# A change to a kernel

A Trainium2 kernel in raw Bass. Each change is traced through the code before it is run; then its result is given, and at the end why.

## The inputs

From the reference program:

~~~python
D_MODEL = 1024
BATCH = 1
SEQ = 1024
DEPTH = 1
DEC_BATCH = 8
DEC_SEQ = 1
PAST_LEN = 1024
PAGE_SIZE = 128
A_HEADS = 4
A_DK = 128
A_DV = 128
A_WIDTH = A_HEADS * A_DK
A_CHUNK = 64
B_WIDTH = 512
B_BLOCKS = 8
B_BW = B_WIDTH // B_BLOCKS
CONV_W = 4
LRU_C = 8.0
C_HEADS = 8
C_KV_HEADS = 2
C_GROUP = C_HEADS // C_KV_HEADS
C_DH = 64
C_WIDTH = C_HEADS * C_DH
CMP_LEN = 32
CMP_STRIDE = 16
SLC_BLK = 64
SLC_TOPN = 16
WINDOW = 512
Q_BLK = 128
SLC_QBLK = 32
ROPE_THETA = 10000.0
ATT_SCALE = C_DH ** -0.5
N_BRANCH = 3
BR_WIDTH = 512
C_KV_COLS = 6 * C_KV_HEADS * C_DH
IN_SIZES = (A_WIDTH, A_WIDTH, A_WIDTH, A_WIDTH, B_WIDTH, B_WIDTH, C_WIDTH, C_KV_COLS, 3 * C_HEADS, C_WIDTH, N_BRANCH * D_MODEL)
N_IN = sum(IN_SIZES)
ALPHA = (2 * DEPTH) ** 0.25
BETA = (8 * DEPTH) ** -0.25
LN_EPS = 1e-5
NEG_INF = -1e30
FORCED_SCORE = 1e9
kernel_name = 'hybrid_hgrn2_rglru_nsa_decoder_step'
~~~

The reference program's inputs, by name, type and shape:

~~~text
x_prompt: float32 [1, 1024, 1024]
x_sample: float32 [8, 1, 1024]
c_prompt: float32 [1, 1024]
c_sample: float32 [8, 1024]
cache_nsa_kv: float32 [1, 80, 128, 4, 2, 64]
page_table: int32 [8, 8]
state_win_kv: float32 [1, 8, 512, 2, 2, 64]
state_hgrn: float32 [1, 8, 4, 128, 128]
state_rglru: float32 [1, 8, 512]
state_conv: float32 [1, 8, 3, 512]
ada_w: float32 [1, 1024, 3072]
ada_b: float32 [1, 3072]
w_in: float32 [1, 1024, 7960]
a_lb: float32 [1, 512]
a_norm_g: float32 [1, 512]
b_conv_w: float32 [1, 4, 512]
b_conv_b: float32 [1, 512]
b_gate_a_w: float32 [1, 8, 64, 64]
b_gate_a_b: float32 [1, 512]
b_gate_x_w: float32 [1, 8, 64, 64]
b_gate_x_b: float32 [1, 512]
b_lambda: float32 [1, 512]
c_cmp_pos: float32 [1, 2, 32, 64]
c_cmp_w1: float32 [1, 2, 2048, 64]
c_cmp_w2: float32 [1, 2, 64, 64]
w_branch: float32 [1, 3, 512, 1024]
w_out: float32 [1, 1024, 1024]
ln_g: float32 [1, 1024]
ln_b: float32 [1, 1024]
~~~

## The kernel

This version passes the check below. Parts that the changes do not touch are left out, as marked.

~~~python
import concourse.bass as bass
from concourse import mybir
F32 = mybir.dt.float32
F32R = mybir.dt.float32r
BF16 = mybir.dt.bfloat16
I32 = mybir.dt.int32
ALU = mybir.AluOpType
ACT = mybir.ActivationFunctionType
AX = mybir.AxisListType.X
MUL, ADD, SUB, MAX, MIN = ALU.mult, ALU.add, ALU.subtract, ALU.max, ALU.min
P = 128
D = 1024
KT = D // P
NS = 8
T = 1024
NT = T // P
TC = NS + T
CH = TC // 3
W = 512
# ... lines 20 to 31 left out
LEVELS = [64, 32, 16, 8, 4, 2, 1]
ND = 6
XR = 128 * 2
BASE = 16512
END = (229368 - BASE) // 4
O_H = 0
O_G = O_H + 2 * KT * TC
O_CS = O_G + 1272
# ... lines 40 to 81 left out
GE8, GE64, GHM, GGM, GG8, GRV, GEPS, GIO, GRP, GN = 128, 192, 200, 208, 210, 218, 219, 220, 236, 368
class Ring:
    def __init__(self, nc, ctx, name, slots):
        self.full = ctx.enter_context(nc.semaphore(name + "_full"))
        self.free = ctx.enter_context(nc.semaphore(name + "_free"))
        self.p, self.c = 0, 0
        self.p0, self.c0 = 0, 0
# ... lines 89 to 92 left out
        self.c0, self.cslots = self.c, slots
# ... lines 94 to 98 left out
    def take(self, eng):
        self.c += 1
        eng.wait_ge(self.full, self.c)
        return (self.c - self.c0 - 1) % self.cslots
class Steps:
    def __init__(self, eng, own):
        self.eng, self.own, self.n = eng, own, {}
    def fire(self, ins, sem):
        ins.then_inc(sem, 1)
        self.n[sem.name] = self.n.get(sem.name, 0) + 1
        return self.n[sem.name]
    def mark(self, sem):
        self.eng.sem_inc(sem, 1)
        self.n[sem.name] = self.n.get(sem.name, 0) + 1
    def __call__(self, ins, sem=None):
        sem = sem or self.own
        self.eng.wait_ge(sem, self.fire(ins, sem))
def w_units():
    u = [("cq0", [(C0, 256)], 2), ("cq1", [(C0 + 256, 256)], 2), ("cg", [(CCG, P)], 2),
         ("cmp", [(CKV, 256)], 2), ("slc", [(CKV + 256, 256)], 2), ("win", [(CKV + 512, 256)], 2),
# ... lines 119 to 125 stand in the diff
        for dp in range(4):
            u.append(("mg", [(CMG + n * D + 256 * dp, 256)], 2))
            u.append(("br%d" % n, [(256 * dp, 256)], 1))
    for q in range(4):
        u.append(("out", [(256 * q, 256)], 2))
    return u
UNITS = w_units()
U_CZ, U_A, U_B, U_M, U_O = 6, 8, 16, 20, 44
def attention_units():
    u = []
    for t in range(NT):
        u.append((0, t, 0, 0, 0, 4))
        for k in (1, 2):
            for hh in range(4):
# ... lines 140 to 143 left out
AU = attention_units()
# ... lines 145 to 154 left out
def layer_program(nc, ctx, a, o):
    def sb(name, off, shape, dt=F32, parts=P):
        n = 1
        for x in shape:
            n *= x
        size = n * (2 if dt == BF16 else 4)
        assert 4 * off + size <= 4 * END, (name, off, size)
        t = nc.alloc_sbuf_tensor_at(name, [parts] + list(shape), dt, offset=BASE + 4 * off)
        return t[tuple([slice(None)] * (len(shape) + 1))]
    def sem(name):
        return ctx.enter_context(nc.semaphore(name))
    ps = ctx.enter_context(nc.psum_tensor("ps", [P, 8, 512], F32))
    H = [sb("h_hi", O_H, [KT, TC], F32R), sb("h_lo", O_H + KT * TC, [KT, TC], F32R)]
    Hf = [x.bitcast(F32) for x in H]
    G = sb("const_g", O_G, [GN])
    ID = G[:, 0:128]
    o_ = O_G + GN
    MOD = sb("mod", o_, [24, 9]); o_ += 216
    PRM = sb("prm", o_, [60]); o_ += 64
    CST = sb("cst", o_, [4, 32]); o_ += 128
# ... lines 175 to 180 left out
    LN = sb("ln", o_, [32]); o_ += 32
# ... lines 182 to 191 left out
    def wslot(u):
        if u < U_O:
            return WS[u % 2]
        return (WS + WX)[u - U_O]
# ... lines 196 to 199 left out
    o_ = O_F + 18432
# ... lines 201 to 211 left out
    QT = sb("qt", O_F + 16128, [4, T])
    o_ = O_F + 20224
    QTOK = sb("qtok", o_, [512])
# ... lines 215 to 227 left out
    TO = sb("to", O_W + 5632, [2, 512])
    W1S = sb("w1s", O_W + 6144, [2, 16, HD])
    o_ = O_F
    PG = sb("pg", o_, [2, 8, 256]); o_ += 4096
    PGC = sb("pgc", o_, [2, 4, 512]); o_ += 4096
# ... lines 233 to 239 left out
    o_ = O_F + 20224
# ... lines 241 to 252 left out
    o_ = O_F + 14864
# ... lines 254 to 258 left out
    YF = sb("yf", O_F, [4, TC])
    SGZ = sb("sgz", O_F + 4128, [2, 512])
    YTK = sb("ytk", O_F + 5152, [2, 512])
    o_ = O_F + 6176
    CGX = sb("cgx", o_, [24], parts=64)
    GX = sb("gx", o_ + 24, [3], parts=64)
    CZX = sb("czx", o_ + 32, [512], parts=64)
    CZ1 = sb("cz1", o_ + 544, [64], parts=64)
    CZ2 = sb("cz2", o_ + 608, [64], parts=64)
    OSB = sb("osb", o_ + 672, [3, 64], parts=64)
    YSM = sb("ysm", o_ + 864, [512], parts=64)
    o_ = O_F
    LM = sb("lm", o_, [8, P], BF16); o_ += 512
    RM = sb("rm", o_, [T], BF16); o_ += 512
# ... lines 273 to 290 stand in the diff
    OT = sb("ot", O_CS + 1024, [TC])
    ATT = sb("att", O_CS + 2056, [2, P])
    YH = [sb("y_hi", O_F, [4, TC], F32R), sb("y_lo", O_F + 4 * TC, [4, TC], F32R)]
    o_ = O_F + 8 * TC
    BXP = sb("bxp", o_, [2, 8 + 3 + T]); o_ += 2 * 1040
    BZ = sb("bz", o_, [2, TC]); o_ += 2 * TC
    BU = sb("bu", o_, [2, TC]); o_ += 2 * TC
    BR = sb("br", o_, [TC]); o_ += TC
    BI = sb("bi", o_, [TC]); o_ += TC
    BA = sb("ba", o_, [TC]); o_ += TC
    BT = sb("bt", o_, [TC]); o_ += TC
    BHS = sb("bhs", o_, [TC]); o_ += TC
# ... lines 303 to 307 left out
    o_ = O_F + 16 * TC
    SGM = sb("sgm", O_CS, [2, TC])
    TMM = sb("tmm", o_, [CH]); o_ += CH
    YST = sb("yst", o_, [TC * 2]); o_ += 2 * TC
# ... lines 312 to 321 left out
    scratch = [nc.dram_tensor("y_spill%d" % n, [P, 4, TC], F32, kind="Internal").ap() for n in range(2)]
    win = a["w_in"][0]
    const_g, const_c, const_a = a["const_g"], a["const_c"], a["const_a"]
    ld = {n: sem("ld_" + n) for n in ("g", "x", "cc", "w1", "lng", "sts", "yst")}
# ... lines 326 to 332 left out
    spilled = sem("spilled")
# ... lines 334 to 340 left out
    def e(name):
        if name not in ev:
            ev[name] = sem(name)
        return ev[name]
# ... lines 345 to 358 left out
    pq = ring("pq", 2)
    pf = ring("pf", 2)
# ... lines 361 to 368 left out
    def yc_transposes(pe, t):
        pe.wait_ge(e("yc_tok"), t)
        b = tz.acquire(pe)
        for i in range(4):
            last = nc.tensor.transpose(ps[:, 4 + b, P * i:P * i + P], YTK[:, (t - 1) % 2, P * i:P * i + P], ID)
        last.then_inc(tz.full, 1)
    def yc_out(act, st, t):
# ... lines 376 to 383 stand in the diff
        total = [0]
        def out_dma(dst, src):
            sp.dma_start(dst, src).then_inc(outs, 16)
            total[0] += 16
        for k, src in ((0, a["c_sample"]), (8, a["c_prompt"])):
            sp.dma_start(C9[k:k + src.shape[0], :], src).then_inc(ld["g"], 16)
        sp.dma_start(G, const_g).then_inc(ld["g"], 16)
        r = 0
        for n in ("ada_b", "a_norm_g", "b_conv_w", "b_conv_b", "b_gate_a_b", "b_gate_x_b", "b_lambda"):
            src = a[n]
            src = (src[0] if len(src.shape) == 2 else src[0].rearrange("w c -> (w c)")).rearrange("(j p) -> j p", p=P)
            sp.dma_start(PRMR[r:r + src.shape[0], :], src).then_inc(ld["g"], 16)
            r += src.shape[0]
# ... lines 397 to 402 left out
        xv = a["x_prompt"][0].rearrange("(t p) d -> p t d", p=P)
        for i in range(8):
# ... lines 405 to 407 left out
            sp.dma_start(XIN[:, i], xv[:, i]).then_inc(ld["x"], 16)
        half = [0]
        def load_half(u, hf):
# ... lines 411 to 416 left out
            for col, w in runs:
                if name.startswith("br"):
                    src = a["w_branch"][0, int(name[2])].rearrange("(k p) n -> p k n", p=P)[:, :, col:col + w]
                elif name == "out":
                    src = a["w_out"][0].rearrange("(k p) n -> p k n", p=P)[:, 4 * hf:4 * hf + 4, col:col + w]
                else:
                    src = win.rearrange("(k p) n -> p k n", p=P)[:, 4 * hf:4 * hf + 4, col:col + w]
                sp.dma_start(RAW[:, n % 3, :, c:c + w], src).then_inc(raw_in[n % 3], 16)
# ... lines 425 to 430 left out
        sp.wait_ge(act3.full, 16)
# ... lines 432 to 434 left out
        sp.dma_start(CC, const_c).then_inc(ld["cc"], 16)
# ... lines 436 to 457 left out
        sp.dma_start(KP[0:1, :], a["page_table"].rearrange("b (o n) -> o (b n)", o=1)).then_inc(ld["cc"], 16)
# ... lines 459 to 465 left out
        sp.wait_ge(ld["cc"], 32)
# ... lines 467 to 469 left out
        for b in range(NS):
# ... lines 471 to 475 left out
            for j in range(8):
                rows = page(j)
                hp = slice(64 * (j % 2), 64 * (j % 2) + 64)
                for par in range(2):
                    dst = PGC[hp, b % 2, j // 2, :].rearrange("q (x par d) -> q par x d", x=4, par=2)[:, par]
                    src = rows.rearrange("o (q par) c -> q par (o c)", par=2)[:, par, 0:256].rearrange("q (x d) -> q x d", x=4)
                    sp.dma_start(dst, src).then_inc(pgc_in[b % 2], 16)
# ... lines 483 to 498 left out
            out_dma(win_s[b, 0:511, :], swin[b, 1:512, :])
        load_unit(U_A)
        load_half(U_A + 1, 0)
        sp.wait_ge(e("yc_done"), 1)
        sp.dma_start(scratch[0], YF).then_inc(spilled, 16)
        sp.dma_start(CA, const_a).then_inc(ld["cc"], 16)
# ... lines 505 to 511 stand in the diff
            sp.wait_ge(spilled, 16 * (h + 2))
            sp.sem_inc(e("a_free"), 1)
            if h < 3:
                sp.dma_start(STS, a["state_hgrn"][0, :, h + 1].rearrange("b k v -> k b v")).then_inc(ld["sts"], 16)
        sp.dma_start(STS, a["state_hgrn"][0, :, 0].rearrange("b k v -> k b v")).then_inc(ld["sts"], 16)
        for h in range(1, 4):
# ... lines 518 to 546 left out
        for m in range(3):
            def y_in(hf):
# ... lines 549 to 553 left out
                sp.dma_start(YST, scratch[2 - m][:, 2 * hf:2 * hf + 2].rearrange("p c t -> p (c t)")).then_inc(ld["yst"], 16)
# ... lines 555 to 567 left out
        for t in range(9):
            if t >= 3:
                sp.wait_ge(e("x_used"), t - 2)
            if t:
                sp.dma_start(XRL[:, t % 3], xv[:, t - 1]).then_inc(adw_in[t % 3], 16)
# ... lines 573 to 582 left out
    def _(pool):
        st = Steps(pool, own["pool"])
# ... lines 585 to 616 left out
        st.fire(nc.gpsimd.memset(W2B[64:128, :, 0:64], 0.0), e("w1_zero"))
        for i in range(2 * NT):
# ... lines 619 to 621 left out
            st(nc.gpsimd.tensor_tensor(d3, d3, TO[:, i % 2, :].rearrange("p (a c) -> p a c", a=4), ADD), e("to_added"))
        pool.wait_ge(e("s4_start"), 1)
        split_unit(U_CZ)
        pool.wait_ge(e("s_hid"), NS)
        for u in range(U_CZ + 1, U_A + 2):
            split_unit(u)
        def differences(h, q):
# ... lines 629 to 650 stand in the diff
            if h:
                splits.update({1: (U_A + 2 * h + 1, 0), 3: (U_A + 2 * h + 1, 1)})
            for kind, i in a_items(h):
                if kind == "F":
                    differences(h - 1, 0)
                if kind == "R" and i % 2 == 0 and i < 6:
                    differences(h - 1, i // 2 + 1)
                if kind == "P" and i in splits:
                    split_half(*splits[i])
        split_unit(U_B + 1)
        for j in range(4):
            if j == 0:
                pool.wait_ge(e("a_free"), 4)
                st.fire(nc.gpsimd.memset(GWB, 0.0), e("gw_zero"))
# ... lines 665 to 669 left out
    def _(pe):
        mm = nc.tensor.matmul
        def split_product(out, wt, ht, ks, wcols, hcols, w_is_lhs):
            last = None
            n = len(ks)
            for i, k in enumerate(ks):
                for j, (x, y) in enumerate(((0, 0), (0, 1), (1, 0))):
                    wa, ha = wt[x][:, k, wcols], ht[y][:, k, hcols]
                    l, r = (wa, ha) if w_is_lhs else (ha, wa)
                    last = mm(out, lhsT=l, rhs=r, start=(i == 0 and j == 0), stop=(i == n - 1 and j == 2))
            return last
# ... lines 681 to 692 left out
        last = nc.tensor.transpose(ps[:, 7, 448:512], POSR.rearrange("p h d -> p (h d)"), ID[0:64, 0:64])
# ... lines 694 to 709 left out
        for d in range(8):
            dc = slice(P * d, P * d + P)
            for hf in range(2):
# ... lines 713 to 715 left out
                last.then_inc(act3.full, 1)
        drain(act3)
        pe.wait_ge(e("h_ready"), 1)
        def tok_cols(t):
            return slice(0, P) if t == 0 else slice(NS + P * (t - 1), NS + P * t)
        def transpose_q(t):
# ... lines 722 to 725 left out
            last.then_inc(tq.full, 1)
# ... lines 727 to 730 left out
            last.then_inc(tr.full, 1)
        weights(1)
        for t in range(9):
# ... lines 734 to 737 left out
            last.then_inc(p1.full, 1)
            if t >= 2:
                transpose_q(t - 1)
        pe.wait_ge(p1.full, 9)
        pe.sem_inc(w_used, 2)
        transpose_q(8)
        def transpose_k(u, t):
            if u == 3:
# ... lines 746 to 749 left out
                last.then_inc(tq.full, 1)
            else:
# ... lines 752 to 754 left out
                nc.tensor.transpose(ps[:, 6 + b, 0:P], KV[:, t - 1, c:c + P], ID).then_inc(tr.full, 1)
# ... lines 756 to 762 left out
        last.then_inc(p1.full, 1)
        weights(2)
        for c in range(3):
            b = p1.acquire(pe)
            last = split_product(ps[:, b, 0:CH], wslot(2), H, range(8), slice(0, P), slice(CH * c, CH * c + CH), True)
            last.then_inc(p1.full, 1)
        pe.wait_ge(p1.full, p1.p)
# ... lines 770 to 772 left out
        for t in range(9):
            c0, n = (0, NS) if t == 0 else (NS + P * (t - 1), P)
            last = nc.tensor.transpose(ps[0:n, b, 24 * t:24 * t + 24], CGT[:, c0:c0 + n], ID[0:24, 0:24])
        last.then_inc(p1.full, 1)
        for u in range(3, 6):
            weights(u)
            for t in range(9):
                b = p1.acquire(pe)
                last = split_product(ps[:, b, 0:256], wslot(u), H, range(8), slice(0, 256), tok_cols(t), False)
                last.then_inc(p1.full, 1)
                if t >= 2:
                    transpose_k(u, t - 1)
            pe.wait_ge(p1.full, p1.p)
# ... lines 786 to 803 left out
        mm(ps[:, 3, P:2 * P], lhsT=HKV[:, 1, :], rhs=W2B[:, 1, :], start=True, stop=True).then_inc(e("cmp_psum"), 1)
# ... lines 805 to 807 left out
        for u, (k, t, hh, g, k0, n) in enumerate(AU):
# ... lines 809 to 812 left out
        def scores(u):
            k, t, hh, g, k0, n = AU[u]
# ... lines 815 to 828 left out
        def transposes(u):
            k, t, hh, g, k0, n = AU[u]
            pe.wait_ge(e("p_exp"), u + 1)
            for c in range(0, n, 4):
# ... lines 833 to 837 left out
                last.then_inc(rg.full, 1)
            need.append((ta.p, tv.p))
        need = []
        def pv(u):
            k, t, hh, g, k0, n = AU[u]
# ... lines 843 to 869 left out
        for x, src in ((0, CS[:, 0:512]), (1, CSR)):
            mm(ps[0:64, x, :], lhsT=G[0:8, GE8:GE8 + 64], rhs=src, start=True, stop=True).then_inc(e("q_exp"), 1)
# ... lines 872 to 876 left out
        def page_transposes(b, groups):
# ... lines 878 to 883 left out
            for i in groups:
# ... lines 885 to 889 left out
                last.then_inc(rg.full, 1)
# ... lines 891 to 904 left out
        for b in range(NS):
# ... lines 906 to 914 left out
            mm(ps[0:8, 6, :], lhsT=qr, rhs=KWT, start=True, stop=True).then_inc(e("s_scored"), 1)
# ... lines 916 to 924 left out
            mm(ps[0:8, 7, 320:320 + NCMP], lhsT=QBD[:, 0, 8 * b:8 * b + 8], rhs=KCS[:, 0:NCMP], start=True, stop=True).then_inc(e("s_cmps"), 1)
# ... lines 926 to 929 left out
            mm(ps[0:8, 7, 384:400], lhsT=G[0:8, GG8:GG8 + 8], rhs=SEL[:, 0:16], start=True, stop=True).then_inc(e("s_imp"), 1)
# ... lines 931 to 951 left out
        for t in range(9):
# ... lines 953 to 956 left out
            last.then_inc(pz.full, 1)
            if t >= 2:
                yc_transposes(pe, t - 1)
        pe.wait_ge(pz.full, 9)
# ... lines 961 to 969 left out
        for i in range(4):
            last = mm(ps[:, 7, 416 + 8 * i:424 + 8 * i], lhsT=YSM[:, P * i:P * i + P], rhs=G[0:64, GE64:GE64 + 8], start=True, stop=True)
# ... lines 972 to 974 left out
        def feature_group(rg, bank0, wt, wcols):
            for c in range(3):
                b = rg.acquire(pe)
                last = split_product(ps[:, bank0 + b, 0:CH], wt, H, range(8), wcols, slice(CH * c, CH * c + CH), True)
                last.then_inc(rg.full, 1)
        def a_group(h, i):
# ... lines 981 to 989 stand in the diff
                last = split_product(ps[:, 3 + b, 0:CH], wslot(u), H, range(8), slice(P, 2 * P),
# ... lines 991 to 1000 stand in the diff
        def a_levels(h, c):
            S = AS[h % 2]
            q = 4 * h + c // 2
            pe.wait_ge(e("x_ready"), q + 1)
            if natt[0]:
                pe.wait_ge(e("att_masked"), natt[0])
            natt[0] += 1
            cc = slice(P * (c % 2), P * (c % 2) + P)
            tc = slice(NS + P * c, NS + P * c + P)
# ... lines 1010 to 1016 stand in the diff
            nc.tensor.transpose(ps[:, 2, 0:P], XQ[:, q % 2, 8, cc], ID).then_inc(e("kot_full"), 1)
        def a_output(h, c):
            S = AS[h % 2]
            q = 4 * h + c // 2
            i = 8 * h + c
            cc = slice(P * (c % 2), P * (c % 2) + P)
            pe.wait_ge(e("att_ready"), i + 1)
            pe.wait_ge(e("kot_ready"), i + 1)
            if i:
# ... lines 1026 to 1035 stand in the diff
                pe.wait_ge(e("att_masked"), natt[0])
# ... lines 1037 to 1043 stand in the diff
            for b in range(NS):
                last = mm(ps[:, 7, 384 + b:385 + b], lhsT=STS[:, b, :], rhs=S["q"][:, b:b + 1], start=True, stop=True)
            last.then_inc(e("os_full"), 1)
        def a_norm(h):
            for c in range(3):
# ... lines 1049 to 1055 stand in the diff
                pe.wait_ge(pq.free, projected[h - 1][0])
                pe.wait_ge(pf.free, projected[h - 1][1])
            for kind, i in a_items(h):
                if kind == "P":
                    a_group(h, i)
                elif kind == "S":
                    a_sample(h - 1)
                elif kind == "R":
# ... lines 1064 to 1071 left out
        drain(pq, pf)
        act3.restart_filling(3)
        ta.restart_filling(3)
        pe.wait_ge(e("chunk_full"), 32)
# ... lines 1076 to 1079 left out
        for j in range(5):
# ... lines 1081 to 1083 left out
            if j:
                pe.wait_ge(gw_in[(j - 1) % 2], 64 * ((j + 1) // 2))
                pe.wait_ge(e("u_ready"), j)
                for x in range(2):
                    for c in range(3):
# ... lines 1089 to 1091 left out
                        last.then_inc(ta.full, 1)
            if j < 4:
                feature_group(act3, 0, wslot(U_B + j), slice(P, 2 * P))
                pe.wait_ge(act3.full, act3.p)
# ... lines 1096 to 1101 left out
        for m in range(3):
            for dp in range(4):
                u = U_M + 8 * m + 2 * dp
                weights(u)
                for i in range(2):
# ... lines 1107 to 1109 left out
                    pe.wait_ge(act3.full, act3.p)
# ... lines 1111 to 1116 left out
                    for x in range(2):
                        for c in range(3):
# ... lines 1119 to 1121 left out
                            last.then_inc(tv.full, 1)
                pe.wait_ge(tv.full, tv.p)
# ... lines 1124 to 1137 left out
        for t in range(9):
            for q in range(4):
# ... lines 1140 to 1144 left out
                if q % 2:
                    last.then_inc(tv.full, 1)
    @block.scalar
    def _(act):
        st = Steps(act, own["act"])
        A = nc.scalar.activation
        CP = ACT.Copy
# ... lines 1152 to 1162 left out
        for t in range(9):
# ... lines 1164 to 1166 left out
            else:
                if t == 1:
                    act.wait_ge(e("h_ready"), 1)
                if t >= 2:
                    act.wait_ge(e("q_roped"), t - 1)
                    act.wait_ge(tq.full, t - 1)
                src = ps[:, b, :].rearrange("p (g h d) -> p g h d", g=2, h=4)
                dst = QTOK.rearrange("p (h g d) -> p g h d", g=2, h=4)
# ... lines 1175 to 1213 left out
        def exps(u):
            k, t, hh, g, k0, n = AU[u]
# ... lines 1216 to 1220 left out
            else:
                s = score_banks(u)[0]
                src = ps[:, s:s + 2, :].rearrange("p b c -> p (b c)")[:, 0:P * n]
# ... lines 1224 to 1263 left out
        for t in range(9):
            act.wait_ge(pz.full, t + 1)
            if t == 0:
                st(A(CS[:, 1304:1816], ps[0:8, 0, :], CP), e("cs_cz"))
            else:
                if t >= 3:
                    act.wait_ge(e("yc_tok"), t - 2)
                st(A(SGZ[:, t % 2, :], ps[:, t % 4, :], ACT.Sigmoid), e("z_sig"))
            if t >= 2:
                yc_out(act, st, t - 1)
        yc_out(act, st, 8)
        act.wait_ge(e("f_psum"), 1)
        st(A(CGX, ps[0:64, 7, 0:24], ACT.Sigmoid), e("f_sig"))
        act.wait_ge(e("f_sbuf"), 1)
        st(A(CZ2, CZ1, ACT.Sigmoid), e("f_sig"))
        def a_group(h, i):
# ... lines 1280 to 1298 stand in the diff
                    st(A(SGA, SGA, ACT.Exp, scale=-1.0))
                    st(A(SGA, SGA, ACT.Ln, bias=1.0), e("sp_ready"))
# ... lines 1301 to 1318 stand in the diff
            bl = S["b"][:, c0:c0 + XR].rearrange("p (n m) -> p n m", m=P)[:, :, P - 1:P]
            st(A(EL[:, qq % 2, :].rearrange("p (n o) -> p n o", o=1), bl, ACT.Exp), e("eb_ready"))
        def a_key(i):
            act.wait_ge(e("kot_full"), i + 1)
            if i >= 2:
                act.wait_ge(e("chunk_full"), i - 1)
# ... lines 1325 to 1337 stand in the diff
                    a_group(h, i)
                elif kind == "F":
                    a_exps(h - 1, 0)
                elif kind == "R":
# ... lines 1342 to 1347 stand in the diff
        act3.restart_emptying(3)
        ta.restart_emptying(3)
        for j in range(5):
            if j < 4:
                for c in range(3):
                    b = act3.take(act)
                    if c == 0:
                        if j == 0:
                            act.wait_ge(e("a_free"), 4)
                        if j >= 2:
                            act.wait_ge(e("b_done"), j - 1)
                        st(A(BXP[:, j % 2, 0:8], ps[:, b, 0:8], CP))
                        st(A(BXP[:, j % 2, 11:3 + CH], ps[:, b, 8:CH], CP), act3.free)
# ... lines 1361 to 1402 left out
    def _(v):
        st = Steps(v, own["dve"])
        V = nc.vector
        tt, ts, stt, cp = V.tensor_tensor, V.tensor_scalar, V.scalar_tensor_tensor, V.tensor_copy
        def bc(x, shape):
            return x.to_broadcast(shape)
        v.wait_ge(e("cols_psum"), 1)
        st(cp(PRM, ps[:, 7, 0:60]))
        st(cp(POST, ps[:, 7, 448:512]))
        st(cp(CST, ps[:, 7, 64:192].rearrange("p (j c) -> p j c", j=4)))
        st(cp(CT, ps[:, 7, 192:264].rearrange("p (k c) -> p k c", k=8)), e("ct_ready"))
        v.wait_ge(e("lam_ln"), 1)
        st(ts(LN[:, 20:24], PRM[:, 56:60], -1.0, 0.0, MUL, MAX))
# ... lines 1416 to 1421 stand in the diff
        v.wait_ge(e("cols_psum"), 2)
        st(tt(HRS, ps[:, 7, 320:384].rearrange("p (d b) -> p d b", d=8), MOD[:, 8:16, 0:8], MUL))
        st(tt(HRS, HRS, MOD[:, 0:8, 0:8], ADD))
        st(cp(H[0][:, :, 0:8], HRS))
        st(tt(H[1][:, :, 0:8], HRS, Hf[0][:, :, 0:8], SUB))
        for d in range(8):
            s = hraw_ring.take(v)
            st(cp(H[0][:, d, NS:TC], HRAW[:, s, :]))
            st(tt(H[1][:, d, NS:TC], HRAW[:, s, :], Hf[0][:, d, NS:TC], SUB), hraw_ring.free)
        st.mark(e("h_ready"))
        def rope(dst, src, tab, n, sem_, parts=P):
            x = src.rearrange("p (h d) -> p h d", d=HD)
            y = dst.rearrange("p (h d) -> p h d", d=HD)
# ... lines 1435 to 1440 left out
            st(tt(y[:, :, 32:64], ta_[:, :, 32:64], tb_[:, :, 0:32], ADD), sem_)
# ... lines 1442 to 1444 left out
        v.wait_ge(ld["cc"], 16)
        for t in range(1, 9):
            v.wait_ge(e("q_tok"), t)
            if t >= 2:
                v.wait_ge(tr.full, t - 1)
# ... lines 1450 to 1491 left out
        def maxes(u):
            k, t, hh, g, k0, n = AU[u]
            v.wait_ge(e("scored"), u + 1)
            s = score_banks(u)[0]
            if k == 0:
# ... lines 1497 to 1499 left out
                src = ps[:, s, :].rearrange("p (h c) -> p h c", c=64)
# ... lines 1501 to 1522 left out
        def o_out(u):
            k, t, hh, g, k0, n = AU[u]
# ... lines 1525 to 1538 left out
            for gg in range(2):
                src = ps[:, bank, :].rearrange("p (a b g d) -> p a b g d", a=2, b=2, g=2)[:, :, :, gg, :]
                wv = w.rearrange("p (a b g) -> p a b g", a=2, b=2)[:, :, :, gg:gg + 1]
                if k == 0:
                    dst = QT[:, 2 * gg:2 * gg + 2, P * t:P * t + P].rearrange("p a (b d) -> p a b d", b=2)
                else:
                    dst = TO[:, n % 2, 256 * gg:256 * gg + 256].rearrange("p (a b d) -> p a b d", a=2, b=2)
# ... lines 1546 to 1555 left out
        v.wait_ge(e("to_added"), 2 * NT)
# ... lines 1557 to 1628 left out
        for t in range(1, 9):
            v.wait_ge(e("z_sig"), t)
            if t >= 3:
                v.wait_ge(tz.full, t - 2)
# ... lines 1633 to 1653 left out
        st(tt(YSM.rearrange("p (h d) -> p h d", d=HD), bc(CZ1.unsqueeze(1), [64, 8, HD]), bc(hm.unsqueeze(2), [64, 8, HD]), MUL), e("f_sbuf"))
# ... lines 1655 to 1657 left out
        v.wait_ge(ld["cc"], 48)
        v.wait_ge(spilled, 16)
        st(cp(LM, CA[:, 0:1024].rearrange("p (l t) -> p l t", l=8)))
        st(cp(RM, CA[:, 1024:2048]))
        st(cp(ONES, CA[:, 2048:2176]), e("a_start"))
        def a_group(h, i):
# ... lines 1664 to 1711 stand in the diff
            if c == 0 and h:
                v.wait_ge(e("a_free"), h)
            st(cp(OT[:, NS + P * c:NS + P * c + P], ps[:, 7, P:2 * P]))
            if c == 0:
                st(cp(STA, ps[:, 7, 2 * P:3 * P]), e("s_ready"))
            else:
# ... lines 1718 to 1737 stand in the diff
                    a_group(h, i)
                elif kind == "F":
                    a_factors(h - 1, 0)
                elif kind == "S":
                    a_sample(h - 1)
                elif kind == "R":
# ... lines 1744 to 1753 left out
        v.wait_ge(e("a_free"), 4)
        st(V.memset(BXP[:, :, 8:11], 0.0))
        def b_conv(j):
# ... lines 1757 to 1764 left out
            c0 = CST[:, j, 0:24].rearrange("p (b w) -> p b w", w=3)
# ... lines 1766 to 1804 left out
        for m in range(3):
            if m:
                v.wait_ge(e("y_used"), m)
                for hf in range(2):
                    v.wait_ge(ld["yst"], 16 * (2 * (m - 1) + hf + 1))
                    for i in range(2):
                        src = YST[:, TC * i:TC * i + TC]
# ... lines 1812 to 1815 left out
            for dt in range(8):
                v.wait_ge(e("sgm_ready"), n + 1)
                for c in range(3):
                    b = tv.take(v)
                    cc = slice(CH * c, CH * c + CH)
                    src = ps[:, 4 + b, 0:CH]
# ... lines 1822 to 1869 left out
def kernel(**inputs):
# ... lines 1871 to 1879 left out
    for n, x in given.items():
        arrays["in_" + n] = x
        ins[n] = nc.dram_tensor("in_" + n, x.shape, mybir.dt.from_np(x.dtype), kind="ExternalInput").ap()
# ... lines 1883 to 1888 left out
~~~

## The check

Each version is built for the chip and then run in the instruction-level simulator with its race detector on. The run must end, and the outputs must be finite and agree with the reference within bounds. A version can fail by a data race, a semaphore race, a deadlock, NaN or inf, wrong values, a read of memory that it has not written, or a refusal by the build. The simulator fills memory that was never written with NaN and refuses most reads of bytes that still belong to an earlier tile.

## Change 1, to the kernel above

~~~diff
--- before.py
+++ after.py
@@ -119,7 +119,7 @@
          ("cz0", [(CCZ, 256)], 2), ("cz1", [(CCZ + 256, 256)], 2)]
     for h in range(4):
         u.append(("aqf", [(P * h, P), (W + P * h, P)], 2))
-        u.append(("aiz", [(2 * W + P * h, P), (3 * W + P * h, P)], 2))
+        u.append(("ai", [(2 * W + P * h, 2 * P)], 2) if h % 2 == 0 else ("az", [(3 * W + P * (h - 1), 2 * P)], 2))
     for j in range(4):
         u.append(("bxz", [(4 * W + P * j, P), (5 * W + P * j, P)], 2))
     for n in (1, 0, 2):
@@ -273,18 +273,18 @@
     ONES = sb("ones", o_, [P]); o_ += 128
     AS = []
     for i in range(2):
-        AS.append(dict(q=sb("aq%d" % i, o_, [TC]), k=sb("ak%d" % i, o_ + TC, [TC]),
-                       b=sb("ab%d" % i, o_ + 2 * TC, [TC]), z=sb("az%d" % i, o_ + 3 * TC, [TC]),
-                       v=sb("av%d" % i, o_ + 4 * TC, [NT, P]), vs=sb("avs%d" % i, o_ + 4 * TC + T, [P], parts=NS)))
-        o_ += 4 * TC + T + 128
-    XQ = sb("xq", o_, [2, 9, XR]); o_ += 2 * 9 * XR
+        AS.append(dict(q=sb("aq%d" % i, o_, [TC]), bk=sb("ak%d" % i, o_ + TC, [TC]),
+                       b=sb("ab%d" % i, o_ + 2 * TC, [TC]), z=sb("az%d" % i, o_ + 3 * TC, [TC])))
+        o_ += 4 * TC
+    AV = [dict(v=sb("av%d" % i, o_ + 1152 * i, [NT, P]), vs=sb("avs%d" % i, o_ + 1152 * i + T, [P], parts=NS)) for i in range(3)]
+    o_ += 3 * 1152
+    XQ = sb("xq", o_, [2, 10, XR]); o_ += 2 * 10 * XR
     DD = sb("dd", o_, [ND, XR]); o_ += ND * XR
     EL = sb("el", o_, [2, 2]); o_ += 8
     SGA = sb("sga", o_, [TC]); o_ += TC
-    MSK = sb("msk", o_, [8, P]); o_ += 1024
+    MSK = sb("msk", o_, [4, P]); o_ += 512
     STA = sb("sta", o_, [P]); o_ += 128
     KOT = sb("kot", o_, [2, P]); o_ += 256
-    YA = sb("ya", o_, [TC]); o_ += TC
     assert o_ <= END, o_ - END
     CA = sb("const_a", O_F + 1152 + 5280, [2176])
     STS = sb("sts", O_CS, [NS, P])
@@ -376,8 +376,11 @@
         q = tz.take(act)
         st(nc.scalar.activation(YF[:, :, NS + P * (t - 1):NS + P * t], ps[:, 4 + q, :].rearrange("p (c t) -> p c t", c=4), ACT.Copy), tz.free)
     def a_items(h):
-        plan = "F P0 P1 R0 P2 R1 P3 P4 R2 P5 R3 P6 P7 R4 P8 S R5 P9 R6 P10 R7 N P11".split()
-        return [(x[0], int(x[1:] or 0)) for x in plan if (x[0] == "P" and h < 4) or (x[0] != "P" and h > 0)]
+        plan = "F P0 P1 R0 P2 R1 P3 P4 R2 P5 R3 P6 P7 R4 P8 S R5 P9 R6 P10 R7 P11 N".split()
+        return [(x[0], int(x[1:] or 0)) for x in plan
+                if (x[0] == "P" and h < 4 and not (h % 2 == 0 and x == "P11")) or (x[0] != "P" and h > 0)]
+    def a_product(h, i):
+        return (0, 3, 12, 15)[h] + (i if i < 3 else i - 3)
     block = ctx.enter_context(nc.Block())
     @block.sync
     def _(sp):
@@ -505,7 +508,7 @@
         load_half(U_A + 1, 1)
         def head_out(h):
             sp.wait_ge(e("ya_done"), h + 1)
-            sp.dma_start(scratch[1][:, h], YA).then_inc(spilled, 16)
+            sp.dma_start(scratch[1][:, h], OT).then_inc(spilled, 16)
             out_dma(o["hgrn_sample"][0, :, h].rearrange("b k v -> k b v"), STS)
             out_dma(o["hgrn_prompt"][0, 0, h], STA)
             sp.wait_ge(outs, total[0])
@@ -629,22 +632,26 @@
             S = AS[h % 2]
             c0 = NS + XR * q
             pool.wait_ge(e("a_scan"), h + 1)
-            for i in range(8):
-                kk = (4 * h + q) * 8 + i
+            for i in range(9):
+                kk = (4 * h + q) * 9 + i
                 if kk >= ND:
-                    pool.wait_ge(e("d_used"), kk - ND + 1)
+                    pool.wait_ge(e("d_exp"), kk - ND + 1)
                 dd = DD[:, kk % ND]
                 if i < 7:
                     m = LEVELS[i]
                     bv = S["b"][:, c0:c0 + XR].rearrange("p (n two m) -> p n two m", two=2, m=m)
                     dv = dd.rearrange("p (n two m) -> p n two m", two=2, m=m)
                     ref = bv[:, :, 0, m - 1:m].to_broadcast([P, XR // (2 * m), m])
-                    st(nc.gpsimd.tensor_tensor(dv[:, :, 0, :], ref, bv[:, :, 0, :], SUB))
+                    kv_ = S["bk"][:, c0:c0 + XR].rearrange("p (n two m) -> p n two m", two=2, m=m)
+                    st(nc.gpsimd.tensor_tensor(dv[:, :, 0, :], ref, kv_[:, :, 0, :], SUB))
                     st.fire(nc.gpsimd.tensor_tensor(dv[:, :, 1, :], bv[:, :, 1, :], ref, SUB), e("d_ready"))
+                elif i == 8:
+                    st.fire(nc.gpsimd.tensor_tensor(dd, S["b"][:, c0:c0 + XR], S["bk"][:, c0:c0 + XR], SUB), e("d_ready"))
                 else:
                     bv = S["b"][:, c0:c0 + XR].rearrange("p (n m) -> p n m", m=P)
                     ref = bv[:, :, P - 1:P].to_broadcast([P, XR // P, P])
-                    st.fire(nc.gpsimd.tensor_tensor(dd.rearrange("p (n m) -> p n m", m=P), ref, bv, SUB), e("d_ready"))
+                    kv_ = S["bk"][:, c0:c0 + XR].rearrange("p (n m) -> p n m", m=P)
+                    st.fire(nc.gpsimd.tensor_tensor(dd.rearrange("p (n m) -> p n m", m=P), ref, kv_, SUB), e("d_ready"))
         for h in range(5):
             later = U_A + 2 * h + 2 if h < 3 else U_B
             splits = {6: (later, 0), 8: (later, 1)}
@@ -981,9 +988,9 @@
             u = U_A + 2 * h + i // 6
             if i % 6 == 0:
                 weights(u)
-            if i in (0, 1, 2, 9, 10, 11):
+            if i < 3 or (i >= 6 and h % 2):
                 b, rg = pq.acquire(pe), pq
-                last = split_product(ps[:, b, 0:CH], wslot(u), H, range(8), slice(0, P) if i < 3 else slice(P, 2 * P),
+                last = split_product(ps[:, b, 0:CH], wslot(u), H, range(8), slice(P, 2 * P) if i >= 9 else slice(0, P),
                                      slice(CH * (i % 3), CH * (i % 3) + CH), True)
             elif i < 6:
                 b, rg = pf.acquire(pe), pf
@@ -991,10 +998,10 @@
                                      slice(CH * (i % 3), CH * (i % 3) + CH), True)
             else:
                 b, rg = pf.acquire(pe), pf
-                for x, t in enumerate(([0], [1, 2, 3, 4], [5, 6, 7, 8])[i - 6]):
-                    last = split_product(ps[:, 3 + b, P * x:P * x + P], wslot(u), H, range(8), slice(0, P), tok_cols(t), False)
+                for x, t in enumerate([0] if i == 6 else [2 * i - 13, 2 * i - 12]):
+                    last = split_product(ps[:, 3 + b, 256 * x:256 * x + 256], wslot(u), H, range(8), slice(0, 256), tok_cols(t), False)
             last.then_inc(rg.full, 1)
-            if i % 6 == 5:
+            if i == 5 or i == 11 - (h + 1) % 2:
                 pe.wait_ge(rg.full, rg.p)
                 pe.sem_inc(w_used, 1)
         natt = [0]
@@ -1010,7 +1017,7 @@
             for i in range(7):
                 x = XQ[:, q % 2, i, cc]
                 mm(ps[:, 5 + i // 4, P * (i % 4):P * (i % 4) + P], lhsT=x, rhs=x, start=True, stop=True)
-            mm(ps[:, 6, 384:512], lhsT=S["k"][:, tc], rhs=S["q"][:, tc], start=True, stop=True).then_inc(e("att_full"), 1)
+            mm(ps[:, 6, 384:512], lhsT=XQ[:, q % 2, 9, cc], rhs=S["q"][:, tc], start=True, stop=True).then_inc(e("att_full"), 1)
             i = 8 * h + c
             if i >= 1:
                 pe.wait_ge(e("kot_ready"), i)
@@ -1026,10 +1033,10 @@
                 pe.wait_ge(e("s_ready"), i)
             if c == 4:
                 pe.wait_ge(e("os_read"), h + 1)
-            mm(ps[:, 7, P:2 * P], lhsT=S["v"][:, c, :], rhs=ATT[:, i % 2], start=True, stop=(c == 0))
+            mm(ps[:, 7, P:2 * P], lhsT=AV[h % 3]["v"][:, c, :], rhs=ATT[:, i % 2], start=True, stop=(c == 0))
             if c:
                 mm(ps[:, 7, P:2 * P], lhsT=STA, rhs=XQ[:, q % 2, 7, cc], start=False, stop=True)
-            mm(ps[:, 7, 2 * P:3 * P], lhsT=KOT[:, i % 2], rhs=S["v"][:, c, :], start=True, stop=True).then_inc(e("chunk_full"), 1)
+            mm(ps[:, 7, 2 * P:3 * P], lhsT=KOT[:, i % 2], rhs=AV[h % 3]["v"][:, c, :], start=True, stop=True).then_inc(e("chunk_full"), 1)
         def a_sample(h):
             S = AS[h % 2]
             if natt[0]:
@@ -1037,7 +1044,7 @@
             natt[0] += 1
             for b in range(NS):
                 last = mm(ps[:, 5 + b // 4, P * (b % 4):P * (b % 4) + P], lhsT=ID[0:8, b:b + 1].to_broadcast([8, P]),
-                          rhs=S["vs"], start=True, stop=True)
+                          rhs=AV[h % 3]["vs"], start=True, stop=True)
             last.then_inc(e("att_full"), 1)
             pe.wait_ge(e("sts_done"), h + 1)
             pe.wait_ge(e("s_ready"), 8 * h + 4)
@@ -1049,7 +1056,7 @@
                 b = pf.acquire(pe)
                 if c == 0:
                     pe.wait_ge(e("sq_ready"), h + 1)
-                mm(ps[:, 3 + b, 0:CH], lhsT=ONES, rhs=YA[:, CH * c:CH * c + CH], start=True, stop=True).then_inc(pf.full, 1)
+                mm(ps[:, 3 + b, 0:CH], lhsT=ONES, rhs=SGA[:, CH * c:CH * c + CH], start=True, stop=True).then_inc(pf.full, 1)
         projected = []
         for h in range(5):
             if h:
@@ -1280,19 +1287,20 @@
             S = AS[h % 2]
             c = i % 3
             cc = slice(CH * c, CH * c + CH)
-            if i < 3 or i >= 9:
-                n = 6 * h + (i if i < 3 else i - 6)
+            if i < 3 or (i >= 6 and h % 2):
+                n = a_product(h, i)
                 act.wait_ge(pq.full, n + 1)
-                if i == 0:
+                if h == 0 and i == 0:
                     act.wait_ge(e("a_start"), 1)
-                if i == 9:
-                    act.wait_ge(e("a_lf"), h + 1)
-                st(A(SGA[:, cc], ps[:, n % 2, 0:CH], ACT.Sigmoid), e("sg_ready"))
+                if i == 6 or (i == 0 and h):
+                    act.wait_ge(e("a_lf"), h + 1 if i else h)
+                if i == 0 and h >= 2:
+                    act.wait_ge(e("ya_done"), h - 1)
+                st(A(SGA[:, cc], ps[:, n % 2, 0:CH], ACT.Tanh, scale=0.5), e("sg_ready"))
             elif i < 6:
                 if i == 3:
-                    act.wait_ge(pq.free, 6 * h + 3)
+                    act.wait_ge(pq.free, a_product(h, 3))
                 b = pf.take(act)
-                st(A(S["k"][:, cc], ps[:, 3 + b, 0:CH], ACT.Sigmoid, scale=-1.0))
                 st(A(S["b"][:, cc], ps[:, 3 + b, 0:CH], CP))
                 st(A(SGA[:, cc], ps[:, 3 + b, 0:CH], ACT.Abs), pf.free)
                 if i == 5:
@@ -1301,18 +1309,23 @@
             else:
                 b = pf.take(act)
                 if i == 6:
-                    st(A(S["vs"], ps[0:8, 3 + b, 0:P], CP), pf.free)
+                    for hh in range(2):
+                        st(A(AV[(h + hh) % 3]["vs"], ps[0:8, 3 + b, P * hh:P * hh + P], CP), pf.free if hh else None)
                 else:
-                    st(A(S["v"][:, 4 * (i - 7):4 * (i - 6), :], ps[:, 3 + b, :].rearrange("p (t v) -> p t v", t=4), CP), pf.free)
+                    src = ps[:, 3 + b, :].rearrange("p (t g v) -> p t g v", t=2, g=2)
+                    for hh in range(2):
+                        st(A(AV[(h + hh) % 3]["v"][:, 2 * i - 14:2 * i - 12, :], src[:, :, hh, :], CP), pf.free if hh else None)
         def a_exps(h, q):
             S = AS[h % 2]
             c0 = NS + XR * q
             qq = 4 * h + q
             act.wait_ge(e("a_scan"), h + 1)
-            for i in range(8):
-                kk = qq * 8 + i
+            if qq >= 2:
+                act.wait_ge(e("chunk_full"), 2 * (qq - 1))
+            for i in range(9):
+                kk = qq * 9 + i
                 act.wait_ge(e("d_ready"), kk + 1)
-                st(A(DD[:, kk % ND], DD[:, kk % ND], ACT.Exp), e("d_exp"))
+                st(A(XQ[:, qq % 2, i if i < 7 else i + 1, :], DD[:, kk % ND], ACT.Exp), e("d_exp"))
             if qq >= 2:
                 act.wait_ge(e("s_ready"), 2 * (qq - 1))
             st(A(XQ[:, qq % 2, 7, :], S["b"][:, c0:c0 + XR], ACT.Exp))
@@ -1325,13 +1338,19 @@
             st(A(KOT[:, i % 2], ps[:, 2, 0:P], CP), e("kot_ready"))
         def a_norm(h):
             act.wait_ge(e("ot_ready"), h + 1)
-            if h:
-                act.wait_ge(e("a_free"), h)
-            st(A(YA, OT, ACT.Square), e("sq_ready"))
+            if h in (0, 2):
+                act.wait_ge(pq.free, a_product(h + 1, 11) + 1)
+            elif h == 1:
+                act.wait_ge(e("a_lf"), 3)
+            st(A(SGA, OT, ACT.Square), e("sq_ready"))
             for c in range(3):
                 b = pf.take(act)
-                st(A(YA[:, CH * c:CH * c + CH], ps[:, 3 + b, 0:CH], ACT.Ln, bias=G[:, GEPS:GEPS + 1], scale=1.0 / P), pf.free)
-            st(A(YA, YA, ACT.Exp, scale=-0.5), e("rms_ready"))
+                st(A(SGA[:, CH * c:CH * c + CH], ps[:, 3 + b, 0:CH], ACT.Ln, bias=G[:, GEPS:GEPS + 1], scale=0.25 / P), pf.free)
+            st(A(SGA, SGA, ACT.Exp, scale=-0.5), e("rms_ready"))
+        def a_sample(h):
+            if h:
+                act.wait_ge(e("os_read"), h)
+            st(A(LN[:, 24:32], AS[h % 2]["bk"][:, 0:8], ACT.Exp, scale=-1.0), e("k_ready"))
         for h in range(5):
             for kind, i in a_items(h):
                 if kind == "P":
@@ -1342,6 +1361,8 @@
                     a_key(8 * (h - 1) + i)
                     if i % 2 == 0 and i < 6:
                         a_exps(h - 1, i // 2 + 1)
+                elif kind == "S":
+                    a_sample(h - 1)
                 elif kind == "N":
                     a_norm(h - 1)
         act.wait_ge(e("prm8_ready"), 1)
@@ -1416,6 +1437,7 @@
         st(tt(LN[:, 20:24], LN[:, 20:24], LN[:, 16:20], ADD))
         st(V.tensor_scalar_mul(C8[:, 0:4], LN[:, 20:24], -LRU_C))
         st(V.tensor_scalar_mul(C8[:, 4:8], LN[:, 20:24], LRU_C), e("prm8_ready"))
+        st(V.tensor_scalar_mul(PRM[:, 24:28], PRM[:, 24:28], 0.25))
         v.wait_ge(e("ada_used"), 8)
         st(tt(MOD[:, 0:16, :], ps[:, 6, 0:144].rearrange("p (j c) -> p j c", c=9), bc(PRM[:, 0:16].unsqueeze(2), [P, 16, 9]), ADD))
         st(V.tensor_scalar_add(MOD[:, 8:16, :], MOD[:, 8:16, :], 1.0), e("mod_ready"))
@@ -1664,48 +1686,50 @@
             S = AS[h % 2]
             c = i % 3
             cc = slice(CH * c, CH * c + CH)
-            if i < 3 or i >= 9:
-                n = 6 * h + (i if i < 3 else i - 6)
+            if i < 3 or (i >= 6 and h % 2):
+                n = a_product(h, i)
                 v.wait_ge(e("sg_ready"), n + 1)
-                st(tt(S["q" if i < 3 else "z"][:, cc], SGA[:, cc], ps[:, n % 2, 0:CH], MUL), pq.free)
+                if i < 3:
+                    dst = S["q"][:, cc]
+                else:
+                    dst = AS[(h - 1 if i < 9 else h) % 2]["z"][:, cc]
+                st(stt(dst, in0=SGA[:, cc], scalar=1.0, in1=ps[:, n % 2, 0:CH], op0=ADD, op1=MUL), pq.free)
             if i == 5:
                 v.wait_ge(e("sp_ready"), h + 1)
+                st(stt(S["bk"], in0=S["b"], scalar=0.0, in1=SGA, op0=MAX, op1=ADD))
                 st(stt(S["b"], in0=S["b"], scalar=0.0, in1=SGA, op0=MIN, op1=SUB), e("a_lf"))
-                st(V.tensor_tensor_scan(S["b"][:, NS:TC], RM, S["b"][:, NS:TC], 0.0, MUL, ADD), e("a_scan"))
+                st(V.tensor_tensor_scan(S["b"][:, NS:TC], RM, S["b"][:, NS:TC], 0.0, MUL, ADD))
+                st(tt(S["bk"][:, NS:TC], S["bk"][:, NS:TC], S["b"][:, NS:TC], ADD), e("a_scan"))
         def a_factors(h, q):
             S = AS[h % 2]
             qq = 4 * h + q
             c0 = NS + XR * q
-            if qq >= 2:
-                v.wait_ge(e("chunk_full"), 2 * (qq - 1))
-            for i in range(9):
+            for i in range(8):
                 x = XQ[:, qq % 2, i, :]
                 if i == 7:
                     v.wait_ge(e("eb_ready"), qq + 1)
                     st(tt(x, x, S["q"][:, c0:c0 + XR], MUL))
                     continue
-                kk = qq * 8 + (i if i < 7 else 7)
-                v.wait_ge(e("d_exp"), kk + 1)
-                if i < 7:
-                    m = LEVELS[i]
-                    def r4(y):
-                        return y.rearrange("p (n two m) -> p n two m", two=2, m=m)
-                    ev_, xv = r4(DD[:, kk % ND]), r4(x)
-                    kv_, qv = r4(S["k"][:, c0:c0 + XR]), r4(S["q"][:, c0:c0 + XR])
-                    tt(xv[:, :, 0, :], kv_[:, :, 0, :], ev_[:, :, 0, :], MUL)
-                    st(tt(xv[:, :, 1, :], qv[:, :, 1, :], ev_[:, :, 1, :], MUL), e("d_used"))
-                else:
-                    st(tt(x, S["k"][:, c0:c0 + XR], DD[:, kk % ND], MUL), e("d_used"))
+                v.wait_ge(e("d_exp"), qq * 9 + i + 1)
+                m = LEVELS[i]
+                xv = x.rearrange("p (n two m) -> p n two m", two=2, m=m)[:, :, 1, :]
+                qv = S["q"][:, c0:c0 + XR].rearrange("p (n two m) -> p n two m", two=2, m=m)[:, :, 1, :]
+                st(tt(xv, xv, qv, MUL))
+            v.wait_ge(e("d_exp"), qq * 9 + 9)
             st.mark(e("x_ready"))
         natt = [0]
         def a_att(h, c):
             natt[0] += 1
             i = 8 * h + c
             v.wait_ge(e("att_full"), natt[0])
-            st(tt(MSK, ps[:, 5:7, :].rearrange("p b (l t) -> p (b l) t", t=P), LM, MUL), e("att_masked"))
+            lv = [ps[:, 5 + x, :].rearrange("p (l t) -> p l t", t=P) for x in range(2)]
+            st(tt(MSK, lv[0], LM[:, 0:4], MUL))
+            st(tt(lv[1], lv[1], LM[:, 4:8], MUL))
+            st(tt(MSK, MSK, lv[1], ADD), e("att_masked"))
             if i >= 2:
                 v.wait_ge(e("chunk_full"), i - 1)
-            st(V.reduce_sum(ATT[:, i % 2], MSK.rearrange("p l t -> p t l"), AX), e("att_ready"))
+            st(tt(MSK[:, 0:2], MSK[:, 0:2], MSK[:, 2:4], ADD))
+            st(tt(ATT[:, i % 2], MSK[:, 0], MSK[:, 1], ADD), e("att_ready"))
         def a_chunk(h, c):
             i = 8 * h + c
             v.wait_ge(e("chunk_full"), i + 1)
@@ -1718,20 +1742,22 @@
                 st(stt(STA, in0=STA, scalar=EL[:, (4 * h + c // 2) % 2, c % 2:c % 2 + 1], in1=ps[:, 7, 2 * P:3 * P], op0=MUL, op1=ADD), e("s_ready"))
         def a_sample(h):
             S = AS[h % 2]
-            st(ts(LN[:, 0:8], S["k"][:, 0:8], -1.0, 1.0, MUL, ADD))
+            v.wait_ge(e("k_ready"), h + 1)
+            st(ts(LN[:, 0:8], LN[:, 24:32], -1.0, 1.0, MUL, ADD))
             v.wait_ge(ld["sts"], 16 * (h + 1))
             st(tt(STS, STS, bc(LN[:, 0:8].unsqueeze(2), [P, 8, P]), MUL))
             natt[0] += 1
             v.wait_ge(e("att_full"), natt[0])
-            st(tt(MSK, ps[:, 5:7, :].rearrange("p b (l t) -> p (b l) t", t=P), bc(S["k"][:, 0:8].unsqueeze(2), [P, 8, P]), MUL), e("att_masked"))
-            st(tt(STS, STS, MSK, ADD), e("sts_done"))
+            for x in range(2):
+                st(tt(MSK, ps[:, 5 + x, :].rearrange("p (l t) -> p l t", t=P), bc(LN[:, 24 + 4 * x:28 + 4 * x].unsqueeze(2), [P, 4, P]), MUL), e("att_masked") if x else None)
+                st(tt(STS[:, 4 * x:4 * x + 4], STS[:, 4 * x:4 * x + 4], MSK, ADD), e("sts_done") if x else None)
             v.wait_ge(e("os_full"), h + 1)
             st(cp(OT[:, 0:8], ps[:, 7, 384:392]), e("os_read"))
         def a_norm(h):
             v.wait_ge(e("sq_ready"), h + 1)
             st(stt(OT, in0=OT, scalar=PRM[:, 24 + h:25 + h], in1=AS[h % 2]["z"], op0=MUL, op1=MUL))
             v.wait_ge(e("rms_ready"), h + 1)
-            st(tt(YA, OT, YA, MUL), e("ya_done"))
+            st(tt(OT, OT, SGA, MUL), e("ya_done"))
         for h in range(5):
             for kind, i in a_items(h):
                 if kind == "P":
~~~

### Trace

1. Hunks in order.
 - w_units: `aiz` per head becomes `ai` (heads h, h+1, 256 columns) at even h and `az` at odd h.
 - Layout: `k` becomes `bk`; v/vs move to three AV slots; XQ goes from 9 to 10 rows; MSK from 8 to 4; YA goes.
 - a_items: N and P11 swap, and P11 is dropped for even h. `a_product` is new.
 - sync: head_out stores OT.
 - Pool differences: 9 per q, gated on d_exp, with S["bk"] as subtrahend.
 - PE: a_group, a_levels, a_output, a_sample, a_norm.
 - ACT: Tanh gate, a_group, a_exps into XQ, a_norm in SGA, new a_sample.
 - DVE: PRM scale 0.25, a_group, factors, att, sample, norm.

2. Space. Per head the old cost was 4*1032+1024+128 = 5280 words, two heads 10560. The new cost is 2*4128 + 3*1152 = 11712, so +1152. XQ adds 512, MSK saves 512, YA saves 1032. Net +120 words, or 480 bytes. The start of this region is in a left-out line, so the total cannot be formed; `assert o_ <= END` guards it. CA sits at O_F+1152+5280 = O_F+6432, 2176 words. LM 512, RM 512, ONES 128 make 1152, so AS[0] covered O_F+1152..6432 and CA formerly began at AS[1]. Now AS[0] ends at 1152+4128 = 5280, AS[1] spans 5280..9408, with q 5280..6312, bk 6312..7344, b 7344..8376, z 8376..9408. CA 6432..8608 overlaps AS[1] bk, b, z. Are those written before CA is read? LM, RM, ONES copies finish before `a_start`, and DVE order puts them before DVE a_group. ACT waits `a_start` at h=0, i=0 before anything. AS[1]["b"] is written in h=1, so this closes.

3. Products numbering. PE pq order: h0: i 0..2 (n 0,1,2); h1: 0..2 (3,4,5), 6..11 (6..11); h2: 12..14; h3: 15..17, 18..23. `a_product(h,i)`: h1,i=6 gives 3+3=6; h3,i=11 gives 15+8=23. Consistent, bank n%2. In `i == 3`, `act.wait_ge(pq.free, a_product(h, 3))` = base+0: i=3 gives i-3=0 instead of 3. In function `i if i<3 else i-3`, i=6 gives 3 and i=3 gives 0. So at h=0 the wait is on pq.free ≥ 0, where the old one was ≥ 6h+3.

4. What did that wait protect? ACT at i=3 writes `SGA[:, cc]` with Abs. At i=0..2 ACT wrote Tanh into SGA[:, cc], and DVE reads it in the stt that increments pq.free. Is it ordered otherwise? ACT i=3, c=0: `b = pf.take(act)` waits pf.full ≥ 1, which PE raises after the product for i=3. PE's pf.acquire waits only on pf slots, not pq. But PE for pq i=2 acquires slot 0, which needs pq.free ≥ 1 (two slots), so product i=2 issues after DVE has freed i=0. Products complete in program order, so P3's full follows DVE's reading of c=0. For c=1: P4's full is later than P3, yet needs no pq.free beyond 1. Then `A(SGA[:, cc1], Abs)` is not ordered after the DVE read of SGA c=1 (pq.free 2) by these lines. c=2 needs pq.free 3.

5. Other order at h=0: plan for h=0 is P0..P10 with no R. PE at i=0 runs `weights(u)`. ACT path for c=1: P4 acquires pf slot 1, free at the start; ACT's waits in between are pq.full n+1, pf.take, and self steps. None refers to DVE's sg_ready consumer.
 - Does a_product really return 0 for (0,3)? `(0, 3, 12, 15)[0] + (i if i < 3 else i - 3)` = 0 + 0 = 0. For h=1: 3, for h=2: 12, for h=3: 15. Values needed are base+3: 3, 6, 15, 18. The wait is therefore short by three everywhere.
 - h=1: wait pq.free ≥ 3, already met before Tanh of P0 of h=1.

6. Does anything else hold at h=0? At the first trip DVE: `v.wait_ge(e("sg_ready"), n+1)`, then stt reading `SGA[:, cc]` with PSUM. ACT after issuing Tanh for c=2 goes to i=3: pf.take, then `A(S["b"][:, cc]...)`, waited on own semaphore, then Abs into SGA c=0. PE's product 3 is 24 matmuls of 344 columns, a few microseconds, so in time DVE's read of c=1 is normally done before. But a race detector works on ordering. For c=0, closed by pq.free ≥ 1 through PE's acquire, provided `acquire` (left out) waits free ≥ p - slots, as `take` implies. For c=1, Abs of i=4 is unordered with DVE's read of SGA c=1; c=2 likewise at i=5.

7. Is there a transitive edge via DVE's later progress to PE? For h=0, PE between P2 and P5 waits only on pf.free (ACT) and `weights(u)` (at i=0, 6); pq.acquire is not called again until h=1's P0. pf has two slots: P5 acquires slot 0 after ACT's free of P3. No DVE edge. With h≥1, R items between P2 and P5 (`P2 R1 P3 P4 R2 P5`) add DVE waits such as att_ready, and DVE runs `P2` before `R1` in its list; R1's attention marks come after DVE's P2, so PE waiting for them in R2, before P5, could give an edge. h=0 has none of those.

8. The full-tile wait: `A(SGA, SGA, Exp)` at i=5 also rewrites SGA; same gap. Pool's `split_half` depends on raw loads, not on DVE's P1/P2. So nothing printed closes h=0.

9. Remaining places. d_ready/d_exp: kk=(4h+q)*9+i, 6 slots, Pool waits d_exp kk-5, matching ACT's in-place-free read of DD. XQ row map: i 0..6 to rows 0..6, i=7 to row 8, i=8 to row 9; row 7 from EL path. ACT's a_exps waits chunk_full 2(qq-1) before overwriting the XQ slot; the transposes and levels of that slot precede its chunks on PE. Fine.

10. Signs. bk = max(f,0)+ln(1+exp(-|f|)) = softplus(f) = -ln(1-sigmoid f), so exp(ref - (bk+b)) = k·exp(ref-b). Good. b-bk' with bk' = bk+b gives -bk, exp = k. Good. Tanh gate: (1+tanh(x/2))·x = 2·silu; two of them give q doubled and z doubled; OT is doubled by q, and PRM ×0.25 with Ln scale 0.25/P makes the norm of the halved OT. OT·PRM/4·2z·rsqrt: 2·0.25·2 = 1. Good.

11. AV: h=0 writes slots 0,1; h=2 writes slots 2,0, while head 1 (slot 1) is in use and head 0 is finished. `z` of head h-1 is written by P6..8 at odd h, before N at the end, and N follows P11. MSK and in-place PSUM `tt(lv[1], lv[1], LM)`: one PSUM tensor input, 4-byte write, legal. att_masked is fired by the MSK sum, which is itself the last PSUM read.

12. a_norm's SGA use at h=0: ACT waits pq.free ≥ a_product(1,11)+1 = 12, so all Tanh readers are done. At h=1 (N of head 1 in trip h=2), `a_lf` ≥ 3, the reader of SGA in head 2's i=5. But after that, `stt(S["b"]..., op1=SUB)` fires a_lf last, so both SGA reads are closed. At h=3 no projections remain. The next head's P0 Tanh waits `ya_done`, h-1, closing DVE's OT·SGA read.

13. Weighing. The riskiest place is the altered guard `act.wait_ge(pq.free, a_product(h, 3))`, which evaluates to 0 at h=0 where three frees protected DVE's gate reads of SGA chunks 1 and 2. No printed line orders ACT's Abs write after them at h=0. The forecast is a race in SBUF on SGA, met early in the first head. The values would probably be right in time order, so a race report comes first.

Verdict before the run: it fails with a data race (chance of passing: 10 in 100).

### Result

The version failed with a data race.

~~~text
RaceCondition: Single-core race (core 0)
WRITE(sga_159) without proper synchronization with prior op READ(sga_159) which is DVE instruction #1176, but this WRITE is only synchronized with DVE instructions through #1175.
Prior Instruction I-21680 : DVE TensorScalarPtr wait:S[sg_ready]>=2 out=[dt.float32@aq0_142_set+344:[[1032, 128], [1, 344]]] in=[dt.float32@sga_159_set+344:[[1032, 128], [1, 344]], 1, dt.float32@ps_set+512:[[4096, 128], [1, 344]]] op0=AluOpType.add reverse0=False op1=AluOpType.mult reverse1=False apply_transpose=False is_tensor_scalar_addr=False is_scalar_tensor_tensor=True is_tensor_tensor_scan=False negate_second_output=False  update:S[pq_free]++1
Current Instruction I-17347 : ACT Activation wait:S[own_act]>=22 out=[dt.float32@sga_159_set+344:[[1032, 128], [1, 344]]] in=[dt.float32@ps_set+2048:[[4096, 128], [1, 344]], 0, 1, 0] func=ActivationFunctionType.Abs  update:S[pf_free]++1
~~~

## Trying a fix

Steps 3, 4 and 6 found this: ACT's Abs writes `sga_159` at +344, chunk 1, unordered with DVE #1176, the read behind `sg_ready` >= 2. `a_product(h, 3)` yields 0 at `h` = 0; the third gate product's number plus one supplies the required 3.

~~~diff
--- before.py
+++ after.py
@@ -1300,5 +1300,5 @@
             elif i < 6:
                 if i == 3:
-                    act.wait_ge(pq.free, a_product(h, 3))
+                    act.wait_ge(pq.free, a_product(h, 2) + 1)
                 b = pf.take(act)
                 st(A(S["b"][:, cc], ps[:, 3 + b, 0:CH], CP))
~~~

The wait becomes 3, 6, 15 and 18 for the four heads, so every DVE read of the gate chunks precedes the first Abs. Each count is reached by products whose Tanh ACT has already issued, so no waiting cycle appears. The guards of P6, P9 and the norm recount correctly. The remaining risk is a later fault hidden by this early stop, in the left-out users of `LN[:, 24:32]` or in the new three-slot value tiles. Chance of passing: 77 in 100.

The patched version passed the check.

The run bears out that the missing wait was the fault, and the check found no second fault behind it, though the patched version was not run on a chip. The patch cures the race and adds little order: at `i` = 3, ACT waits for all three frees, chunk 2's too, before the first `Abs`, so that overlap is given up. The try's "guards of P6, P9 and the norm" is loose: the changed code waits on `a_lf` at `i == 6` and has no such guard at P9, whose overwrite of `SGA` rests on that earlier wait and on the two-slot `pq`. The tanh gate, `bk`, the shared value slots and the rest of the change stay.

## Why change 1 failed

The rule is in the code: an overwrite by another engine needs a wait on an increment that fires once the read is complete, or a chain that leads there. Before the change, `act.wait_ge(pq.free, 6 * h + 3)` gave that order to all three chunks; afterwards only chunk 0 kept one at the first head, through PE's acquire in the two-slot `pq`.

On a chip the order is missing too; the Trainium skill's architecture page calls unsynced concurrent access a real hazard. Two further products of 24 matmuls each (P3 and P4) stand before the write, so wrong data is unlikely; not run.

The trace in hindsight. Steps 3, 4 and 6 decided it: the guard evaluates to 0, chunk 0 is covered through PE's acquire, and chunk 1 is the first open one.

Step 9 is wrong where it says "row 7 from EL path". Row 7 is written by `A(XQ[:, qq % 2, 7, :], S["b"][:, c0:c0 + XR], ACT.Exp)`; `EL` is a separate write that follows it.

The numbers recount correctly: +120 words, the `a_product` values, 12 for the norm's wait, gate factor 1. The patched version's run agrees with steps 2 and 10 to 12 on space, signs and `AV` slots. Step 6 rested on the left-out `acquire`, which the message bears out; step 7's edge for later heads rested on left-out lines and was not tested by a run.

To carry over. When a literal semaphore count is replaced by an index helper, evaluate the helper at every argument used, including values for which the helper numbers no item: here i=3 is no `pq` product, and the helper returned the base of the head instead of base plus three.
